# A change to a kernel

A Trainium2 kernel in Tile for eight cores. Each change is traced through the code before it is run; then its result is given, and at the end why.

## The inputs

From the reference program:

~~~python
D_MODEL = 2048
BATCH = 1
SEQ = 1024
DEPTH = 1
N_META = 16
MIX_WIDTH = D_MODEL
CONV_HEADS = 8
CONV_CH = MIX_WIDTH // 2
CONV_K = 31
POOL_WINDOWS = (2, 4, 8, 16)
POOL_GROUPS = len(POOL_WINDOWS)
POOL_CH = MIX_WIDTH - CONV_CH
POOL_GROUP_CH = POOL_CH // POOL_GROUPS
IN_COLS = 2 * CONV_CH + POOL_CH
N_EXPERT_GROUPS = 4
EXPERTS_PER_GROUP = 8
N_EXPERTS = N_EXPERT_GROUPS * EXPERTS_PER_GROUP
TOP_K = 2
EXPERT_HIDDEN = D_MODEL // 4
EXPERT_BLOCK = 128
DEEPNORM_ALPHA = (2.0 * DEPTH) ** 0.25
DEEPNORM_BETA = (8.0 * DEPTH) ** -0.25
LN_EPS = 1e-5
kernel_name = "hymba_conformer_pool_hmoe_deepnorm"
_first_inputs = setup_float32
_narrow_inputs = setup_float32
~~~

The reference program's inputs, by name, type and shape, before any split over the cores:

~~~text
x: bfloat16 [1, 1024, 2048]
meta_tokens: bfloat16 [16, 2048]
ln_in_g: bfloat16 [2048]
ln_in_b: bfloat16 [2048]
w_in: bfloat16 [1, 2048, 3072]
b_in: bfloat16 [1, 3072]
conv_w: bfloat16 [1, 31, 1, 1024]
conv_b: bfloat16 [1, 1024]
conv_ln_g: bfloat16 [1, 1024]
conv_ln_b: bfloat16 [1, 1024]
pool_w: bfloat16 [1, 4, 256, 256]
pool_b: bfloat16 [1, 4, 256]
pool_scale: bfloat16 [1, 1024]
w_out: bfloat16 [1, 2048, 2048]
b_out: bfloat16 [1, 2048]
ln_mix_g: bfloat16 [1, 2048]
ln_mix_b: bfloat16 [1, 2048]
router_group_w: bfloat16 [1, 2048, 4]
router_group_b: bfloat16 [1, 4]
router_expert_w: bfloat16 [1, 2048, 32]
router_expert_b: bfloat16 [1, 32]
w_gate: bfloat16 [1, 32, 2048, 512]
w_up: bfloat16 [1, 32, 2048, 512]
w_down: bfloat16 [1, 32, 512, 2048]
ln_ffn_g: bfloat16 [1, 2048]
ln_ffn_b: bfloat16 [1, 2048]
~~~

## The kernel

This version passes the check below. Parts that the changes do not touch are left out, as marked.

~~~python
import concourse.bass as bass
import concourse.tile as tile
from concourse import mybir
BF = mybir.dt.bfloat16
F32 = mybir.dt.float32
I32 = mybir.dt.int32
U32 = mybir.dt.uint32
ACT = mybir.ActivationFunctionType
ALU = mybir.AluOpType
GROUPS = [list(range(8))]
ALPHA = 2.0 ** 0.25
# ... lines 12 to 18 stand in the diff
        "conv_w": (None, None, None, cg),
        "conv_b": (None, cg),
# ... lines 21 to 29 stand in the diff
    shape = list(v.shape)
    shape[axis] = n
    return v.to_broadcast(shape)
def kernel(tc, ins, outs):
    nc = tc.nc
    out = outs[0]
    pid = nc.partition_id()
    half = pid // 4
    cg = pid % 4
    dram = tc.tile_pool(name="dram", bufs=1, space=bass.MemoryType.DRAM)
    arena_p = tc.tile_pool(name="arena", bufs=1)
    keep_p = tc.tile_pool(name="keep", bufs=1)
    with dram as dr, arena_p as arena, keep_p as keep:
        K = 1024
# ... lines 44 to 50 stand in the diff
        nc.scalar.dma_start(out=hx[14:30, 0, :], in_=ins["meta_tokens"][:, :])
        nc.scalar.dma_start(out=hx[0:30, 1, :], in_=ins["x"][0, 482:512, :])
        for i in range(4):
            nc.sync.dma_start(out=xt[i][:], in_=ins["x"][0, bass.ds(half * 512 + i * 128, 128), :])
        w_in = at([128, 3, 16, 256], BF, "w_in", 48 * K)
        for j in (0, 1, 2):
            for q in range(2):
                nc.sync.dma_start(
                    out=w_in[:, j, q * 8:(q + 1) * 8, :],
                    in_=ins["w_in"][0, q * 1024:(q + 1) * 1024, bass.ds(cg * 256 + j * 1024, 256)].rearrange("(k p) c -> p k c", p=128),
                )
        wo = [at([128, 4, 2048], BF, f"wo{q}", (96 + 16 * q) * K) for q in range(4)]
        ident = keep.tile([128, 128], BF, name="ident")
        nc.gpsimd.memset(ident[:], 1.0)
        nc.gpsimd.affine_select(out=ident[:], in_=ident[:], pattern=[[1, 128]], compare_op=ALU.is_equal, fill=0.0, base=0, channel_multiplier=-1)
        identf = keep.tile([128, 128], F32, name="identf")
        nc.vector.tensor_copy(identf[:], ident[:])
        ones = keep.tile([128, 128], BF, name="ones")
        nc.vector.memset(ones[:], 1.0)
        upper = keep.tile([128, 128], BF, name="upper")
# ... lines 71 to 78 stand in the diff
        nc.gpsimd.iota(iP[:], pattern=[[0, 1]], base=0, channel_multiplier=1, allow_small_or_imprecise_dtypes=True)
        tab = keep.tile([128, 8], F32, name="tab")
        for g in range(4):
            nc.vector.memset(tab[:, g:g + 1], 1.0 / (2 << g))
            nc.vector.memset(tab[:, g + 4:g + 5], 1.0 / (2 << g))
        tab2 = keep.tile([128, 8], F32, name="tab2")
        nc.vector.memset(tab2[:, 0:4], 0.0)
        nc.vector.memset(tab2[:, 4:8], 1.0)
        invw = keep.tile([128, 1], F32, name="invw")
        nc.vector.tensor_copy(invw[:], tab[:, bass.ds(pid, 1)])
        mpad = keep.tile([128, 1], F32, name="mpad")
        nc.vector.tensor_copy(mpad[:], tab2[:, bass.ds(pid, 1)])
        mixg = at([128, 2048], BF, "mixg", 24 * K)
        mixb = at([128, 2048], BF, "mixb", 28 * K)
        h1 = keep.tile([128, 2048], BF, name="h1")
        def rstd_of(pool, var, n, tag):
            r = pool.tile([128, 1], F32, name="rstd" + tag)
            t = pool.tile([128, 1], F32, name="vare" + tag)
            nc.vector.tensor_scalar(out=t[:n], in0=var, scalar1=EPS, scalar2=None, op0=ALU.add)
            nc.gpsimd.tensor_tensor(out=r[:n], in0=t[:n], in1=mhalf[:n], op=ALU.pow)
            return r
        def ln_stats(pool, src, n, tag):
            st = pool.tile([128, 4, 6], F32, name="st" + tag)
            for c in range(4):
                nc.vector.bn_stats(out=st[:n, c, :], in_=src[:n, c * 512:(c + 1) * 512])
            mv = pool.tile([128, 2], F32, name="mv" + tag)
            nc.vector.bn_aggr(out=mv[:n], in_=st[:n])
            return mv, rstd_of(pool, mv[:n, 1:2], n, tag)
        with tc.tile_pool(name="pa", bufs=1) as pa:
# ... lines 108 to 116 left out
            addrows("lig", ins["ln_in_g"][:], 16)
            addrows("lib", ins["ln_in_b"][:], 16)
            for j, nm in enumerate(("ba", "bg", "bu")):
                nc.sync.dma_start(out=rows[r0:r0 + 2, :], in_=ins["b_in"][0, bass.ds(cg * 256 + j * 1024, 256)].rearrange("(n p) -> n p", p=128))
                vec[nm] = r0
                r0 += 2
            addrows("cb", ins["conv_b"][0, :], 2)
            addrows("pb", ins["pool_b"][0, 0, :], 2)
            addrows("ps", ins["pool_scale"][0, :], 2)
            addrows("clg", ins["conv_ln_g"][0, :], 8)
            addrows("clb", ins["conv_ln_b"][0, :], 8)
            cw = pa.tile([32, 256], BF, name="cw")
            nc.scalar.dma_start(out=cw[0:31, :], in_=ins["conv_w"][0, :, 0, :])
            pw = pa.tile([128, 2, 256], BF, name="pw")
            nc.scalar.dma_start(out=pw[:], in_=ins["pool_w"][0, 0].rearrange("(k p) e -> p k e", p=128))
            cols = keep.tile([128, 64], F32, name="cols")
            cwT = pa.tile([128, 2, 32], BF, name="cwT")
            psA = tc.tile_pool(name="psA", bufs=2, space=bass.MemoryType.PSUM)
            with psA as ps:
                tp0 = ps.tile([128, 64], BF, name="tp0", tag="tp")
                nc.tensor.transpose(tp0[:], rows[:], ident[:64, :64])
                nc.vector.tensor_copy(cols[:], tp0[:])
                for ct in range(2):
                    tp1 = ps.tile([128, 32], BF, name="tp1", tag="tp")
                    nc.tensor.transpose(tp1[:, :31], cw[:31, ct * 128:(ct + 1) * 128], ident[:31, :31])
# ... lines 142 to 145 left out
                nc.vector.tensor_mul(pbs[:], cols[:, vec["pb"]:vec["pb"] + 2], cols[:, vec["ps"]:vec["ps"] + 2])
                diag = at([128, 2, 31, 128], BF, "diag", 32 * K)
                for ct in range(2):
                    nc.gpsimd.tensor_tensor(
                        out=diag[:, ct], in0=bcast(ident[:], 1, 31),
                        in1=bcast(cwT[:, ct, :31], 2, 128), op=ALU.mult)
                hsel = at([32, 2048], BF, "hsel", 132 * K)
                nc.vector.tensor_copy(hsel[:30].unsqueeze(1), hx[:30, bass.ds(half, 1), :])
                srcs = [(hsel, 30)] + [(xt[i], 128) for i in range(4)]
                for i, (t, n) in enumerate(srcs):
                    mv, rs = ln_stats(pa, t, n, f"f{i}")
                    nc.vector.tensor_scalar(out=t[:n], in0=t[:n], scalar1=mv[:n, 0:1], scalar2=rs[:n], op0=ALU.subtract, op1=ALU.mult)
                hT = at([128, 16, NT], BF, "hT", 72 * K)
                for kt in range(16):
                    tp = ps.tile([128, NT], BF, name="tpx", tag="tp")
                    ks = slice(kt * 128, (kt + 1) * 128)
                    nc.tensor.transpose(tp[:, 0:30], hsel[:30, ks], ident[:30, :30])
                    for i in range(4):
                        nc.tensor.transpose(tp[:, 30 + i * 128:158 + i * 128], xt[i][:, ks], ident[:])
                    if kt % 2 == 0:
                        nc.scalar.activation(hT[:, kt, :], tp[:], ACT.Identity, bias=col("lib", kt), scale=col("lig", kt))
                    else:
                        nc.vector.tensor_scalar(out=hT[:, kt, :], in0=tp[:], scalar1=col("lig", kt), scalar2=col("lib", kt), op0=ALU.mult, op1=ALU.add)
                NH = NT // 2
                def proj(j, ct):
                    p = ps.tile([128, 2, 512], F32, name="pj", tag="big")
                    for s in range(2):
                        for kt in range(16):
                            nc.tensor.matmul(p[:, s, :NH], lhsT=w_in[:, j, kt, ct * 128:(ct + 1) * 128],
                                             rhs=hT[:, kt, s * NH:(s + 1) * NH], start=(kt == 0), stop=(kt == 15))
# ... lines 176 to 179 left out
                for ct in range(2):
                    pg = proj(1, ct)
                    sig = pa.tile([128, 2, NH], BF, name="sig")
                    nc.scalar.activation(sig[:], pg[:, :, :NH], ACT.Sigmoid, bias=col("bg", ct))
                    pv = proj(0, ct)
                    v = pa.tile([128, NT], BF, name=f"v{ct}")
                    nc.vector.scalar_tensor_tensor(out=v[:].rearrange("p (a b) -> p a b", a=2), in0=pv[:, :, :NH], scalar=col("ba", ct), in1=sig[:], op0=ALU.add, op1=ALU.mult)
                    nc.vector.tensor_scalar(out=v[:, 0:14], in0=v[:, 0:14], scalar1=mpad[:], scalar2=None, op0=ALU.mult)
                    vt.append(v)
# ... lines 189 to 191 left out
                for ct in range(2):
                    pu = proj(2, ct)
                    u = pa.tile([128, NT], F32, name="u")
                    nc.scalar.activation(u[:].rearrange("p (a b) -> p a b", a=2), pu[:, :, :NH], ACT.Identity, bias=col("bu", ct))
                    cs = pa.tile([128, NT + 1], F32, name="cs")
                    nc.vector.memset(cs[:, 0:1], 0.0)
                    nc.vector.tensor_tensor_scan(out=cs[:, 1:NT + 1], data0=onesf[:], data1=u[:], initial=0.0, op0=ALU.mult, op1=ALU.add)
                    win = pa.tile([128, 512], F32, name="win")
                    nc.vector.tensor_tensor(out=win[:], in0=cs[:, 31:543], in1=cs[:, bass.ds(31 - wwin, 512)], op=ALU.subtract)
                    nc.vector.scalar_tensor_tensor(out=d[:, ct, :], in0=win[:], scalar=invw[:], in1=u[:, 30:], op0=ALU.mult, op1=ALU.subtract)
                for ct in range(2):
                    pc = ps.tile([128, 512], F32, name="pc", tag="c")
                    for k in range(31):
                        nc.tensor.matmul(pc[:], lhsT=diag[:, ct, k, :], rhs=vt[ct][:, k:k + 512], start=(k == 0), stop=(k == 30))
                    nc.scalar.activation(send[:, :, ct, :], pc[:].rearrange("p (s t) -> p s t", s=8), ACT.Identity, bias=col("cb", ct))
                for et in range(2):
                    pp = ps.tile([128, 512], F32, name="pp", tag="c")
                    for ct in range(2):
                        nc.tensor.matmul(pp[:], lhsT=pw[:, ct, et * 128:(et + 1) * 128], rhs=d[:, ct, :], start=(ct == 0), stop=(ct == 1))
                    nc.scalar.activation(send[:, :, 2 + et, :], pp[:].rearrange("p (s t) -> p s t", s=8), ACT.Identity, bias=pbs[:, et:et + 1], scale=col("ps", et))
            for q in range(4):
                nc.sync.dma_start(out=wo[q][:], in_=ins["w_out"][0, q * 512:(q + 1) * 512, :].rearrange("(k p) c -> p k c", p=128))
            xo = at([128, 2048], BF, "xo", 0)
            lig = at([128, 2048], BF, "ligb", 4 * K)
            lib = at([128, 2048], BF, "libb", 8 * K)
            bo = at([128, 2048], BF, "bob", 12 * K)
            res = at([128, 2048], F32, "res", 16 * K)
            nc.sync.dma_start(out=xo[0:64, :], in_=ins["x"][0, bass.ds(pid * 64, 64), :])
            nc.sync.dma_start(out=xo[64:128, :], in_=ins["x"][0, bass.ds(pid * 64 + 512, 64), :])
            nc.sync.dma_start(out=lig[:], in_=ins["ln_in_g"][:].unsqueeze(0).to_broadcast([128, 2048]))
            nc.sync.dma_start(out=lib[:], in_=ins["ln_in_b"][:].unsqueeze(0).to_broadcast([128, 2048]))
            nc.sync.dma_start(out=bo[:], in_=ins["b_out"][0:1, :].to_broadcast([128, 2048]))
            nc.sync.dma_start(out=mixg[:], in_=ins["ln_mix_g"][0:1, :].to_broadcast([128, 2048]))
            nc.sync.dma_start(out=mixb[:], in_=ins["ln_mix_b"][0:1, :].to_broadcast([128, 2048]))
            mvo, rso = ln_stats(pa, xo, 128, "o")
            nc.vector.tensor_scalar(out=res[:], in0=xo[:], scalar1=mvo[:, 0:1], scalar2=rso[:], op0=ALU.subtract, op1=ALU.mult)
            nc.gpsimd.tensor_mul(res[:], res[:], lig[:])
            nc.gpsimd.tensor_add(res[:], res[:], lib[:])
# ... lines 230 to 237 stand in the diff
                inc = cc.remote_dma_broadcast_einops(recv[:], send[:], remote_sem=s0, rearrange="R p S c t -> S p R c t")
                cc.wait_inc(s0, inc, acquire=[recv[:]])
            psB = tc.tile_pool(name="psB", bufs=1, space=bass.MemoryType.PSUM)
            with psB as ps:
                sq = at([128, 8, 128], BF, "sq", 80 * K)
                rv = recv[:].rearrange("p r c t -> p r (c t)")
                nc.vector.tensor_mul(sq[:], rv[:, :, 0:128], rv[:, :, 0:128])
                pst = ps.tile([128, 2, 128], F32, name="pst")
                rh = recv[:].rearrange("p (h g) c t -> p h g c t", h=2)
                sqh = sq[:].rearrange("p (h g) (c t) -> p h g c t", h=2, c=2)
                for w, src in enumerate((rh, sqh)):
                    for kt in range(8):
                        nc.tensor.matmul(pst[:, w, :], lhsT=ones[:], rhs=src[:, :, kt // 2, kt % 2, :], start=(kt == 0), stop=(kt == 7))
                mu = pa.tile([128, 128], F32, name="mu")
                nc.scalar.mul(mu[:], pst[:, 0, :], 1.0 / 1024)
                musq = pa.tile([128, 128], F32, name="musq")
                nc.vector.tensor_mul(musq[:], mu[:], mu[:])
                var = pa.tile([128, 128], F32, name="var")
                nc.vector.scalar_tensor_tensor(out=var[:], in0=pst[:, 1, :], scalar=1.0 / 1024, in1=musq[:], op0=ALU.mult, op1=ALU.subtract)
                nc.vector.tensor_scalar(out=var[:], in0=var[:], scalar1=0.0, scalar2=EPS, op0=ALU.max, op1=ALU.add)
                sd = pa.tile([128, 128], F32, name="sd")
                nc.scalar.activation(sd[:], var[:], ACT.Sqrt)
                rsd = pa.tile([128, 128], F32, name="rsd")
                nc.vector.reciprocal(rsd[:], sd[:])
                z = at([128, 2, 4, 2, 64], F32, "z", 72 * K)
                for h in range(2):
                    m_b = bcast(bcast(mu[:, h * 64:(h + 1) * 64], 1, 2), 1, 4)
                    r_b = bcast(bcast(rsd[:, h * 64:(h + 1) * 64], 1, 2), 1, 4)
                    nc.vector.tensor_tensor(out=z[:, h], in0=rh[:, h, :, 0:2, :], in1=m_b, op=ALU.subtract)
                    nc.vector.tensor_tensor(out=z[:, h], in0=z[:, h], in1=r_b, op=ALU.mult)
                yc = at([128, 8, 2, 64], BF, "yc", 82 * K)
                for kt in range(8):
                    nc.scalar.activation(yc[:, kt], z[:, :, kt // 2, kt % 2, :], ACT.Silu, bias=col("clb", kt), scale=col("clg", kt))
                yp = at([128, 4, 2, 2, 64], BF, "yp", 84 * K)
                for h in range(2):
                    nc.gpsimd.tensor_copy(yp[:, :, :, h, :], rh[:, h, :, 2:4, :])
                pm = [ps.tile([128, 512], F32, name=f"pm{n}") for n in range(4)]
                order = list(range(8, 16)) + list(range(8))
                for oi, kt in enumerate(order):
                    for n in range(4):
                        lhsT = yp[:, (kt - 8) // 2, kt % 2] if kt >= 8 else yc[:, kt]
                        nc.tensor.matmul(pm[n][:], lhsT=lhsT, rhs=wo[kt // 4][:, kt % 4, n * 512:(n + 1) * 512], start=(oi == 0), stop=(oi == 15))
                st = pa.tile([128, 4, 6], F32, name="stm")
                for n in range(4):
                    sl = slice(n * 512, (n + 1) * 512)
                    nc.vector.tensor_tensor(out=res[:, sl], in0=pm[n][:], in1=res[:, sl], op=ALU.add)
                    nc.vector.bn_stats(out=st[:, n, :], in_=res[:, sl])
                mvm = pa.tile([128, 2], F32, name="mvm")
                nc.vector.bn_aggr(out=mvm[:], in_=st[:])
# ... lines 287 to 296 stand in the diff
                nc.scalar.dma_start(out=rw[:, :, 4:36], in_=ins["router_expert_w"][0].rearrange("(k p) g -> p k g", p=128))
                rb = pa.tile([128, 36], BF, name="rb")
                nc.scalar.dma_start(out=rb[:, 0:4], in_=ins["router_group_b"][0:1, :].to_broadcast([128, 4]))
                nc.scalar.dma_start(out=rb[:, 4:36], in_=ins["router_expert_b"][0:1, :].to_broadcast([128, 32]))
                h1T = at([128, 16, 128], BF, "h1T", 76 * K)
                for q in range(2):
                    tq = ps.tile([128, 8, 128], BF, name="tq")
                    for k in range(8):
                        kt = q * 8 + k
                        nc.tensor.transpose(tq[:, k, :], h1[:, kt * 128:(kt + 1) * 128], ident[:])
                    nc.scalar.copy(h1T[:, q * 8:(q + 1) * 8, :], tq[:])
                plg = ps.tile([128, 36], F32, name="plg")
                for kt in range(16):
                    nc.tensor.matmul(plg[:], lhsT=h1T[:, kt, :], rhs=rw[:, kt, :], start=(kt == 0), stop=(kt == 15))
                lg = pa.tile([128, 40], F32, name="lg")
                nc.vector.memset(lg[:, 4:8], -1e30)
                nc.vector.tensor_tensor(out=lg[:, 0:4], in0=plg[:, 0:4], in1=rb[:, 0:4], op=ALU.add)
                nc.vector.tensor_tensor(out=lg[:, 8:40], in0=plg[:, 4:36], in1=rb[:, 4:36], op=ALU.add)
                gm = pa.tile([128, 8], F32, name="gm")
                gi = pa.tile([128, 8], U32, name="gi")
                nc.vector.max(out=gm[:], in_=lg[:, 0:8])
# ... lines 318 to 321 left out
                nc.vector.tensor_scalar(out=pen[:], in0=iR[:, 0:4], scalar1=gif[:], scalar2=-1e30, op0=ALU.not_equal, op1=ALU.mult)
                em = pa.tile([128, 4, 8], F32, name="em")
                nc.vector.tensor_tensor(out=em[:], in0=lg[:, 8:40].rearrange("p (a b) -> p a b", a=4), in1=bcast(pen[:], 2, 8), op=ALU.add)
                emf = em[:].rearrange("p a b -> p (a b)")
                et8 = pa.tile([128, 8], F32, name="et8")
                ei8 = pa.tile([128, 8], U32, name="ei8")
                nc.vector.max(out=et8[:], in_=emf)
                nc.vector.max_index(out=ei8[:], in_max=et8[:], in_values=emf)
                ef = pa.tile([128, 2], F32, name="ef")
                nc.vector.tensor_copy(ef[:], ei8[:, 0:2])
                ngm = pa.tile([128, 2], F32, name="ngm")
                nc.vector.tensor_scalar(out=ngm[:, 0:1], in0=gm[:, 0:1], scalar1=-1.0, scalar2=None, op0=ALU.mult)
                nc.vector.tensor_scalar(out=ngm[:, 1:2], in0=et8[:, 0:1], scalar1=-1.0, scalar2=None, op0=ALU.mult)
                eg = pa.tile([128, 4], F32, name="eg")
                gs = pa.tile([128, 1], F32, name="gs")
                nc.scalar.activation(eg[:], lg[:, 0:4], ACT.Exp, bias=ngm[:, 0:1], accum_out=gs[:])
                p2 = pa.tile([128, 1], F32, name="p2")
                nc.scalar.activation(p2[:], et8[:, 1:2], ACT.Exp, bias=ngm[:, 1:2])
                den = pa.tile([128, 1], F32, name="den")
                nc.vector.scalar_tensor_tensor(out=den[:], in0=p2[:], scalar=1.0, in1=gs[:], op0=ALU.add, op1=ALU.mult)
                g12 = pa.tile([128, 2], F32, name="g12")
                nc.vector.reciprocal(g12[:, 0:1], den[:])
# ... lines 344 to 351 stand in the diff
                GT = pa.tile([32, 128], F32, name="GT")
                nc.vector.tensor_copy(GT[:], pgt[:])
                GrT = keep.tile([32, 128], F32, name="GrT")
                with tc.collective(replica_groups=GROUPS, shared_outs=[GrT[:]], sems=1) as cc:
# ... lines 356 to 476 stand in the diff
            ev = at([128, 8, 2048], BF, "ev", 32 * K)
            with tc.collective(replica_groups=GROUPS, shared_outs=[ev[:]], sems=1) as cc:
                (s4,) = cc.sems
                inc = cc.remote_dma_broadcast_einops(ev[:], fin[:], remote_sem=s4, repeat="R p f -> S p R f")
                cc.wait_inc(s4, inc, acquire=[ev[:]])
            for h in range(2):
                nc.sync.dma_start(out=out[0, h * 512:(h + 1) * 512, :].rearrange("(r t) d -> t r d", r=8), in_=ev[h * 64:(h + 1) * 64, :, :])
~~~

## The check

Each version is built for the chip and then run in the instruction-level simulator with its race detector on. The run must end, and the outputs must be finite and agree with the reference within bounds. A version can fail by a data race, a semaphore race, a deadlock, NaN or inf, wrong values, a read of memory that it has not written, or a refusal by the build. The simulator fills memory that was never written with NaN and refuses most reads of bytes that still belong to an earlier tile. Tile gives a tile its slot at its first write; tiles of one tag take their slots in the order in which the code first writes them, while other ready work may be reordered; a deadlock over slots is found when the kernel is built. The race detector takes semaphore waits and drains, with what follows from them, as order. Queue order serves between TensorE's matmuls and transposes, except in the row-tile case below; on another engine it does not order a compute instruction's write after an earlier compute instruction's read, whatever the distance. It also counts as data races, when nothing orders them, two engines on one PSUM bank and 32-partition quadrant, reads included; two matmuls from different row tiles of one tiling mode into one bank and quadrant; and two Pool instructions in which different Q7 cores both read or both write the same 16 partitions, the cores being counted from each operand's start partition. A wait on an engine's compute instruction covers its earlier compute instructions. Most reads of SBUF or PSUM bytes last written under another tensor's name are refused, padding included.

## Change 1, to the kernel above

~~~diff
--- before.py
+++ after.py
@@ -12,7 +12,6 @@
 EPS = 1e-5
 HALO = 30
 NT = 512 + HALO
-NBLK = 2
 def input_shard_spec():
     cg = ("core_b", "hbm")
     return {
@@ -21,9 +20,6 @@
         "pool_w": (None, cg, None, None),
         "pool_b": (None, cg, None),
         "pool_scale": (None, cg),
-        "w_gate": (None, ("core_a", "core_b", "hbm"), None, None),
-        "w_up": (None, ("core_a", "core_b", "hbm"), None, None),
-        "w_down": (None, ("core_a", "core_b", "hbm"), None, None),
     }
 def bcast(ap, axis, n):
     v = ap.unsqueeze(axis)
@@ -44,7 +40,7 @@
         def at(shape, dt, name, off):
             return arena.tile(shape, dt, name=name, offset=off)
         hall = dr.tile([1024, 2048], BF, name="hall")
-        part = dr.tile([1152, 2048], BF, name="part")
+        part = [dr.tile([1024, 1024], BF, name=f"part{i}") for i in range(2)]
         xt = [at([128, 2048], BF, f"x{i}", 136 * K + 4 * K * i) for i in range(4)]
         hx = at([32, 2, 2048], BF, "hx", 152 * K)
         nc.vector.memset(hx[:, 0, :], 0.0)
@@ -71,8 +67,10 @@
         nc.gpsimd.affine_select(out=upper[:], in_=ones[:], pattern=[[1, 128]], compare_op=ALU.is_gt, fill=0.0, base=0, channel_multiplier=-1)
         mhalf = keep.tile([128, 1], F32, name="mhalf")
         nc.vector.memset(mhalf[:], -0.5)
-        it128 = keep.tile([128, 128], F32, name="it128")
-        nc.gpsimd.iota(it128[:], pattern=[[1, 128]], base=0, channel_multiplier=0, allow_small_or_imprecise_dtypes=True)
+        it256 = keep.tile([128, 256], BF, name="it256")
+        nc.gpsimd.iota(it256[:], pattern=[[1, 256]], base=0, channel_multiplier=0, allow_small_or_imprecise_dtypes=True)
+        itx = keep.tile([128, 32], F32, name="itx")
+        nc.gpsimd.iota(itx[:].rearrange("p (a b) -> p a b", a=8), pattern=[[1, 8], [8, 4]], base=0, channel_multiplier=0, allow_small_or_imprecise_dtypes=True)
         iR = keep.tile([128, 8], F32, name="iR")
         nc.gpsimd.iota(iR[:], pattern=[[1, 8]], base=0, channel_multiplier=0, allow_small_or_imprecise_dtypes=True)
         iP = keep.tile([128, 1], F32, name="iP")
@@ -230,8 +228,9 @@
             nc.vector.scalar_tensor_tensor(out=res[:], in0=res[:], scalar=ALPHA, in1=bo[:], op0=ALU.mult, op1=ALU.add)
             zt = at([128, 2048], BF, "zt", 92 * K)
             nc.gpsimd.memset(zt[:], 0.0)
-            for a in range(9):
-                nc.sync.dma_start(out=part[a * 128:(a + 1) * 128, :], in_=zt[:])
+            for hp in part:
+                for a in range(4):
+                    nc.sync.dma_start(out=hp[a * 256:(a + 1) * 256, :].rearrange("(p a) d -> p (a d)", p=128), in_=zt[:])
             recv = pa.tile([128, 8, 4, 64], BF, name="recv")
             with tc.collective(replica_groups=GROUPS, shared_outs=[recv[:]], sems=1) as cc:
                 (s0,) = cc.sems
@@ -287,10 +286,13 @@
                 rsm = rstd_of(pa, mvm[:, 1:2], 128, "m")
                 nc.vector.scalar_tensor_tensor(out=res[:], in0=res[:], scalar=mvm[:, 0:1], in1=mixg[:], op0=ALU.subtract, op1=ALU.mult)
                 nc.vector.scalar_tensor_tensor(out=h1[:], in0=res[:], scalar=rsm[:], in1=mixb[:], op0=ALU.mult, op1=ALU.add)
-                with tc.collective(replica_groups=GROUPS, shared_outs=[hall[:]], sems=1) as cc:
-                    (s1,) = cc.sems
-                    inc = cc.remote_dma_broadcast_einops(hall[:], h1[:], remote_sem=s1, repeat="R p f -> S (R p) f")
-                    cc.wait_inc(s1, inc, acquire=[hall[:]])
+                def ag_h1(q):
+                    hv = hall[:, :].rearrange("(r q) f -> r q f", r=8)[:, q * 64:(q + 1) * 64, :]
+                    with tc.collective(replica_groups=GROUPS, shared_outs=[hv], sems=1) as cc:
+                        (s1,) = cc.sems
+                        inc = cc.remote_dma_broadcast_einops(hv, h1[q * 64:(q + 1) * 64, :], remote_sem=s1, repeat="R p f -> S R p f")
+                        cc.wait_inc(s1, inc, acquire=[hv])
+                ag_h1(0)
                 rw = pa.tile([128, 16, 36], BF, name="rw")
                 with nc.allow_non_contiguous_dma("router weights"):
                     nc.scalar.dma_start(out=rw[:, :, 0:4], in_=ins["router_group_w"][0].rearrange("(k p) g -> p k g", p=128))
@@ -344,8 +346,8 @@
                 nc.vector.tensor_mul(g12[:, 1:2], g12[:, 0:1], p2[:])
                 G = pa.tile([128, 32], F32, name="G")
                 G2 = pa.tile([128, 32], F32, name="G2")
-                nc.vector.tensor_scalar(out=G[:], in0=it128[:, 0:32], scalar1=ef[:, 0:1], scalar2=g12[:, 0:1], op0=ALU.is_equal, op1=ALU.mult)
-                nc.vector.tensor_scalar(out=G2[:], in0=it128[:, 0:32], scalar1=ef[:, 1:2], scalar2=g12[:, 1:2], op0=ALU.is_equal, op1=ALU.mult)
+                nc.vector.tensor_scalar(out=G[:], in0=itx[:], scalar1=ef[:, 0:1], scalar2=g12[:, 0:1], op0=ALU.is_equal, op1=ALU.mult)
+                nc.vector.tensor_scalar(out=G2[:], in0=itx[:], scalar1=ef[:, 1:2], scalar2=g12[:, 1:2], op0=ALU.is_equal, op1=ALU.mult)
                 nc.vector.tensor_add(G[:], G[:], G2[:])
                 pgt = ps.tile([32, 128], F32, name="pgt")
                 nc.tensor.transpose(pgt[:], G[:], identf[:])
@@ -356,121 +358,202 @@
                     (s2,) = cc.sems
                     inc = cc.remote_dma_broadcast_einops(GrT[:], GT[:], remote_sem=s2, rearrange="R (S e) t -> S (R e) t", sizes={"e": 4})
                     cc.wait_inc(s2, inc, acquire=[GrT[:]])
-        with tc.tile_pool(name="pb", bufs=2) as pb, tc.tile_pool(name="psC", bufs=1, space=bass.MemoryType.PSUM) as ps:
-            slots = [0, 1, 2, 3, 4, 5, 6, 7, 8, 9, 0, 1]
-            wt = []
+                ag_h1(1)
+        with tc.tile_pool(name="pb", bufs=1) as pb, tc.tile_pool(name="psC", bufs=1, space=bass.MemoryType.PSUM) as ps:
+            S = {}
+            for i in (3, 2, 5, 0, 6, 7, 8, 1, 4):
+                S[i] = at([128, 8192], BF, f"slot{i}", 16 * i * K)
+            def load(nm, e, slot):
+                k = 4 if nm == "w_down" else 16
+                v = S[slot][:].rearrange("p (k f) -> p k f", k=k)
+                nc.sync.dma_start(out=v, in_=ins[nm][0, bass.ds(pid + 8 * e, 1)].rearrange("o (k p) f -> p (o k) f", p=128))
+                return v
+            wg, wu, wd = [None] * 4, [None] * 4, [None] * 4
+            wg[0] = load("w_gate", 0, 3)
+            wu[0] = load("w_up", 0, 2)
+            wg[1] = load("w_gate", 1, 5)
+            wu[1] = load("w_up", 1, 0)
+            wg[2] = load("w_gate", 2, 6)
+            wu[2] = load("w_up", 2, 7)
+            wg[3] = load("w_gate", 3, 8)
+            wu[3] = load("w_up", 3, 1)
+            wd[0] = load("w_down", 0, 4)
+            def small(shape, name, dt=F32):
+                return keep.tile(shape, dt, name=name)
+            pgr = ps.tile([128, 8, 4], F32, name="pgr", tag="tp", bufs=2)
+            nc.tensor.transpose(pgr[:].rearrange("p a b -> p (a b)"), GrT[:], identf[:32, :32])
+            maskf = small([128, 8, 4], "maskf")
+            nc.vector.tensor_scalar(out=maskf[:], in0=pgr[:], scalar1=0.0, scalar2=None, op0=ALU.is_gt)
+            maskb = small([128, 32], "maskb", BF)
+            nc.vector.tensor_copy(maskb[:], maskf[:].rearrange("p a b -> p (a b)"))
+            ppx = ps.tile([128, 2, 8, 4], F32, name="ppx", tag="tp", bufs=2)
+            nc.tensor.matmul(ppx[:, 1].rearrange("p a b -> p (a b)"), lhsT=ones[:], rhs=maskb[:], start=True, stop=True)
+            nc.tensor.matmul(ppx[:, 0].rearrange("p a b -> p (a b)"), lhsT=upper[:], rhs=maskb[:], start=True, stop=True)
+            tot = small([128, 4, 8], "tot")
+            nc.vector.tensor_copy(tot[:], ppx[:, 1].rearrange("p r e -> p e r"))
+            incl = small([128, 4, 9], "incl")
+            nc.vector.memset(incl[:, :, 0:1], 0.0)
             for e in range(4):
-                ws = []
-                for j, nm in enumerate(("w_gate", "w_up", "w_down")):
-                    off = slots[e * 3 + j] * 16 * K
-                    if j < 2:
-                        t = at([128, 16, 512], BF, f"{nm}{e}", off)
-                        nc.sync.dma_start(out=t[:], in_=ins[nm][0, e].rearrange("(k p) f -> p k f", p=128))
-                    else:
-                        t = at([128, 4, 2048], BF, f"{nm}{e}", off)
-                        nc.sync.dma_start(out=t[:], in_=ins[nm][0, e].rearrange("(k p) f -> p k f", p=128))
-                    ws.append(t)
-                wt.append(ws)
-            pgr = ps.tile([128, 32], F32, name="pgr", tag="tp", bufs=2)
-            nc.tensor.transpose(pgr[:], GrT[:], identf[:32, :32])
-            Gr = keep.tile([128, 8, 4], F32, name="Gr")
-            nc.vector.tensor_copy(Gr[:].rearrange("p a b -> p (a b)"), pgr[:])
-            maskf = keep.tile([128, 8, 4], F32, name="maskf")
-            nc.vector.tensor_scalar(out=maskf[:], in0=Gr[:], scalar1=0.0, scalar2=None, op0=ALU.is_gt)
-            maskb = keep.tile([128, 32], BF, name="maskb")
-            nc.vector.tensor_copy(maskb[:], maskf[:].rearrange("p a b -> p (a b)"))
-            ppx = ps.tile([128, 2, 32], F32, name="ppx", tag="tp", bufs=2)
-            nc.tensor.matmul(ppx[:, 0, :], lhsT=upper[:], rhs=maskb[:], start=True, stop=True)
-            nc.tensor.matmul(ppx[:, 1, :], lhsT=ones[:], rhs=maskb[:], start=True, stop=True)
-            tot = keep.tile([128, 8, 4], F32, name="tot")
-            nc.vector.tensor_copy(tot[:].rearrange("p a b -> p (a b)"), ppx[:, 1, :])
-            base = keep.tile([128, 9, 4], F32, name="base")
-            nc.vector.memset(base[:, 0, :], 0.0)
-            for r in range(8):
-                nc.vector.tensor_add(base[:, r + 1, :], base[:, r, :], tot[:, r, :])
-            pos = keep.tile([128, 8, 4], F32, name="pos")
-            nc.vector.tensor_tensor(out=pos[:], in0=ppx[:, 0, :].rearrange("p (a b) -> p a b", a=8), in1=base[:, 0:8, :], op=ALU.add)
-            mm = keep.tile([128, 8, 4], F32, name="mm")
-            nc.vector.tensor_scalar(out=mm[:], in0=maskf[:], scalar1=-4096.0, scalar2=4096.0, op0=ALU.mult, op1=ALU.add)
-            nc.vector.tensor_add(pos[:], pos[:], mm[:])
-            vals = keep.tile([128, 4, 8, 5], BF, name="vals")
-            nc.vector.tensor_copy(vals[:, :, :, 0], bcast(iP[:].to_broadcast([128, 8]), 1, 4))
-            nc.vector.tensor_copy(vals[:, :, :, 1], bcast(iR[:], 1, 4))
-            nc.vector.tensor_copy(vals[:, :, :, 2], Gr[:].rearrange("p r e -> p e r"))
-            nc.vector.tensor_tensor(out=vals[:, :, :, 3], in0=Gr[:].rearrange("p r e -> p e r"), in1=vals[:, :, :, 2], op=ALU.subtract)
-            nc.vector.memset(vals[:, :, :, 4], 1.0)
-            def block(e, b):
-                wg, wu, wd = wt[e]
-                oh = pb.tile([128, 8, 128], BF, name="oh")
-                pe_ = pos[:, :, e]
-                if b:
-                    pe2 = pb.tile([128, 8], F32, name="pe2")
-                    nc.vector.tensor_scalar(out=pe2[:], in0=pe_, scalar1=-128.0 * b, scalar2=None, op0=ALU.add)
-                    pe_ = pe2[:]
-                nc.vector.tensor_tensor(out=oh[:], in0=bcast(it128[:], 1, 8), in1=bcast(pe_, 2, 128), op=ALU.is_equal)
-                pix = ps.tile([128, 5], F32, name="pix", tag="tp", bufs=2)
+                nc.vector.tensor_tensor_scan(out=incl[:, e, 1:9], data0=ones[:, 0:8], data1=tot[:, e, :], initial=0.0, op0=ALU.mult, op1=ALU.add)
+            pos = small([128, 8, 4], "pos")
+            nc.vector.tensor_tensor(out=pos[:], in0=ppx[:, 0], in1=incl[:, :, 0:8].rearrange("p e r -> p r e"), op=ALU.add)
+            nc.vector.scalar_tensor_tensor(out=pos[:], in0=maskf[:], scalar=-4096.0, in1=pos[:], op0=ALU.mult, op1=ALU.add)
+            nc.vector.tensor_scalar(out=pos[:], in0=pos[:], scalar1=4096.0, scalar2=None, op0=ALU.add)
+            cnt = small([1, 4], "cnt")
+            nc.vector.tensor_copy(cnt[:], incl[0:1, :, 8])
+            cmax = small([1, 1], "cmax")
+            nc.vector.tensor_reduce(out=cmax[:], in_=cnt[:], axis=mybir.AxisListType.X, op=ALU.max)
+            cmi = small([1, 1], "cmi", I32)
+            nc.vector.tensor_scalar(out=cmi[:], in0=cmax[:], scalar1=255.0, scalar2=None, op0=ALU.add)
+            gtok = small([128, 8], "gtok")
+            nc.vector.tensor_reduce(out=gtok[:], in_=pgr[:], axis=mybir.AxisListType.X, op=ALU.add)
+            vals = small([128, 8, 5], "vals", BF)
+            nc.gpsimd.tensor_copy(vals[:, :, 0], iP[:].to_broadcast([128, 8]))
+            nc.gpsimd.tensor_copy(vals[:, :, 1], iR[:])
+            nc.gpsimd.memset(vals[:, :, 4], 1.0)
+            nc.vector.tensor_copy(vals[:, :, 2], gtok[:])
+            nc.vector.tensor_tensor(out=vals[:, :, 3], in0=gtok[:], in1=vals[:, :, 2], op=ALU.subtract)
+            xT = [pb.tile([128, 16, 256], BF, name=f"xT{e}") if e < 2 else at([128, 16, 256], BF, f"xT{e}", (128 + 8 * e) * K) for e in range(4)]
+            hb = pb.tile([128, 4, 4, 256], BF, name="hb")
+            rf = small([1, 2, 4], "rf")
+            ri = small([1, 2, 4], "ri", I32)
+            gidx = small([128, 4, 2], "gidx", U32)
+            sidx = small([128, 4, 2], "sidx", U32)
+            gate = small([128, 4, 2], "gate")
+            ET = mybir.EngineType
+            def counts():
+                nc.vector.tensor_scalar(out=rf[:, 0, :], in0=cnt[:], scalar1=1.0, scalar2=256.0, op0=ALU.max, op1=ALU.min)
+                nc.vector.tensor_scalar(out=rf[:, 1, :], in0=cnt[:], scalar1=128.0, scalar2=511.0, op0=ALU.is_gt, op1=ALU.mult)
+                nc.vector.tensor_scalar(out=rf[:, 1, :], in0=rf[:, 1, :], scalar1=1.0, scalar2=None, op0=ALU.add)
+                nc.vector.tensor_copy(ri[:], rf[:])
+            def gather(e):
+                oh = pb.tile([128, 8, 256], BF, name="oh", tag="xg", bufs=3)
                 for r in range(8):
-                    nc.tensor.matmul(pix[:], lhsT=oh[:, r, :], rhs=vals[:, e, r, :], start=(r == 0), stop=(r == 7))
-                ix = pb.tile([128, 5], F32, name="ix")
-                nc.vector.tensor_copy(ix[:], pix[:])
-                tok = pb.tile([128, 1], F32, name="tok")
-                nc.vector.scalar_tensor_tensor(out=tok[:], in0=ix[:, 1:2], scalar=128.0, in1=ix[:, 0:1], op0=ALU.mult, op1=ALU.add)
-                gidx = pb.tile([128, 1], U32, name="gidx")
-                nc.vector.tensor_copy(gidx[:], tok[:])
-                inv = pb.tile([128, 1], F32, name="inv")
-                nc.vector.tensor_scalar(out=inv[:], in0=ix[:, 4:5], scalar1=-1.0, scalar2=1.0, op0=ALU.mult, op1=ALU.add)
-                off = pb.tile([128, 1], F32, name="off")
-                nc.vector.scalar_tensor_tensor(out=off[:], in0=iP[:], scalar=1024.0, in1=inv[:], op0=ALU.add, op1=ALU.mult)
-                sidx = pb.tile([128, 1], U32, name="sidx")
-                nc.vector.tensor_tensor(out=sidx[:], in0=tok[:], in1=off[:], op=ALU.add)
-                gate = pb.tile([128, 1], F32, name="gate")
-                nc.vector.tensor_tensor(out=gate[:], in0=ix[:, 2:3], in1=ix[:, 3:4], op=ALU.add)
-                xg = pb.tile([128, 2048], BF, name="xg")
-                nc.gpsimd.indirect_dma_start(out=xg[:], out_offset=None, in_=hall[:, :], in_offset=bass.IndirectOffsetOnAxis(ap=gidx[:], axis=0))
-                xT = pb.tile([128, 16, 128], BF, name="xT")
-                for q in range(2):
-                    tq = ps.tile([128, 8, 128], BF, name="tq2", tag="tp", bufs=2)
-                    for k in range(8):
-                        kt = q * 8 + k
-                        nc.tensor.transpose(tq[:, k, :], xg[:, kt * 128:(kt + 1) * 128], ident[:])
-                    nc.vector.tensor_copy(xT[:, q * 8:(q + 1) * 8, :], tq[:])
-                pg = ps.tile([128, 4, 128], F32, name="pg")
-                pu = ps.tile([128, 4, 128], F32, name="pu")
-                for (pp, w) in ((pg, wg), (pu, wu)):
-                    for m in range(4):
-                        for kt in range(16):
-                            nc.tensor.matmul(pp[:, m, :], lhsT=w[:, kt, m * 128:(m + 1) * 128], rhs=xT[:, kt, :], start=(kt == 0), stop=(kt == 15))
-                sg = pb.tile([128, 4, 128], F32, name="sg")
-                nc.scalar.activation(sg[:], pg[:], ACT.Silu)
-                hb = pb.tile([128, 4, 128], BF, name="hb")
-                nc.vector.tensor_tensor(out=hb[:], in0=pu[:], in1=sg[:], op=ALU.mult)
-                y = pb.tile([128, 2048], BF, name="y")
-                for n in range(4):
-                    py = ps.tile([128, 512], F32, name="py", bufs=4)
-                    for k in range(4):
-                        nc.tensor.matmul(py[:], lhsT=hb[:, k, :], rhs=wd[:, k, n * 512:(n + 1) * 512], start=(k == 0), stop=(k == 3))
-                    if n % 2:
-                        nc.scalar.activation(y[:, n * 512:(n + 1) * 512], py[:], ACT.Identity, scale=gate[:])
-                    else:
-                        nc.vector.tensor_scalar(out=y[:, n * 512:(n + 1) * 512], in0=py[:], scalar1=gate[:], scalar2=None, op0=ALU.mult)
-                nc.gpsimd.indirect_dma_start(out=part[:, :], out_offset=bass.IndirectOffsetOnAxis(ap=sidx[:], axis=0), in_=y[:], in_offset=None,
-                                             oob_is_err=True, compute_op=ALU.add)
-            for e in range(4):
-                for b in range(NBLK):
-                    block(e, b)
-        with tc.tile_pool(name="pc", bufs=1) as pc:
+                    nc.vector.tensor_scalar(out=oh[:, r, :], in0=it256[:], scalar1=pos[:, r, e:e + 1], scalar2=None, op0=ALU.is_equal)
+                pix = ps.tile([128, 2, 8], F32, name="pix", tag="tp", bufs=2)
+                for b in range(2):
+                    for r in range(8):
+                        nc.tensor.matmul(pix[:, b, 0:5], lhsT=oh[:, r, b * 128:(b + 1) * 128], rhs=vals[:, r, :], start=(r == 0), stop=(r == 7))
+                ix = pb.tile([128, 2, 5], F32, name="ix", bufs=2)
+                nc.vector.tensor_copy(ix[:], pix[:, :, 0:5])
+                tok = pb.tile([128, 2], F32, name="tok", bufs=2)
+                nc.vector.scalar_tensor_tensor(out=tok[:], in0=ix[:, :, 1], scalar=128.0, in1=ix[:, :, 0], op0=ALU.mult, op1=ALU.add)
+                nc.vector.tensor_copy(gidx[:, e, :], tok[:])
+                inv = pb.tile([128, 2], F32, name="inv", bufs=2)
+                nc.vector.tensor_scalar(out=inv[:], in0=ix[:, :, 4], scalar1=-4096.0, scalar2=4096.0, op0=ALU.mult, op1=ALU.add)
+                nc.vector.tensor_tensor(out=sidx[:, e, :], in0=tok[:], in1=inv[:], op=ALU.add)
+                nc.vector.tensor_tensor(out=gate[:, e, :], in0=ix[:, :, 2], in1=ix[:, :, 3], op=ALU.add)
+                for b in range(2):
+                    xg = pb.tile([128, 2048], BF, name="xg", tag="xg", bufs=3)
+                    nc.gpsimd.indirect_dma_start(out=xg[:], out_offset=None, in_=hall[:, :], in_offset=bass.IndirectOffsetOnAxis(ap=gidx[:, e, b:b + 1], axis=0))
+                    for q in range(2):
+                        tq = ps.tile([128, 8, 128], BF, name="tq2", tag="tp", bufs=2)
+                        for k in range(8):
+                            kt = q * 8 + k
+                            nc.tensor.transpose(tq[:, k, :], xg[:, kt * 128:(kt + 1) * 128], ident[:])
+                        if q:
+                            nc.scalar.copy(xT[e][:, q * 8:(q + 1) * 8, b * 128:(b + 1) * 128], tq[:])
+                        else:
+                            nc.vector.tensor_copy(xT[e][:, q * 8:(q + 1) * 8, b * 128:(b + 1) * 128], tq[:])
+            def moe(late):
+                counts()
+                sh, sh2 = [], []
+                for e in range(4):
+                    n = nc.values_load(ri[0:1, 0, e:e + 1], engines=[ET.PE], min_val=1, max_val=256)
+                    r = nc.tensor.shape_register(e)
+                    nc.tensor.move_shape([r], [[(1, n)]])
+                    sh.append(r)
+                    n2 = nc.values_load(ri[0:1, 1, e:e + 1], engines=[ET.PE, ET.DVE, ET.Activation], min_val=1, max_val=512)
+                    regs = []
+                    for eng in (nc.tensor, nc.vector, nc.scalar):
+                        r = eng.shape_register(4 + e)
+                        eng.move_shape([r], [[(1, n2)]])
+                        regs.append(r)
+                    sh2.append(regs)
+                for e in range(4):
+                    gather(e)
+                for e in range(4):
+                    for m2 in range(2):
+                        pp = []
+                        for wx in (wg[e], wu[e]):
+                            p = ps.tile([128, 2, 256], F32, name="pgu", tag="mm", bufs=6)
+                            for mi in range(2):
+                                m = m2 * 2 + mi
+                                for kt in range(16):
+                                    o, x = p[:, mi, :], xT[e][:, kt, :]
+                                    if kt:
+                                        o, x = o.shape_from_register(sh[e]), x.shape_from_register(sh[e])
+                                    nc.tensor.matmul(o, lhsT=wx[:, kt, m * 128:(m + 1) * 128], rhs=x, start=(kt == 0), stop=(kt == 15))
+                            pp.append(p)
+                        sg = pb.tile([128, 2, 256], BF, name="sg", bufs=2)
+                        nc.scalar.activation(sg[:], pp[0][:], ACT.Silu)
+                        nc.vector.tensor_tensor(out=hb[:, e, 2 * m2:2 * m2 + 2, :], in0=pp[1][:], in1=sg[:], op=ALU.mult)
+                    if e < 2:
+                        late(e)
+                for h in range(2):
+                    for e in range(4):
+                        for b in range(2):
+                            yb = xT[b][:, 4 * e:4 * e + 4, :].rearrange("p a c -> p (a c)")
+                            pe, dv, ac = sh2[e]
+                            for n in range(2):
+                                c = (2 * h + n) * 512
+                                p = ps.tile([128, 512], F32, name="py", tag="mm", bufs=6)
+                                for k in range(4):
+                                    o, x = p[:], wd[e][:, k, c:c + 512]
+                                    if b:
+                                        o, x = o.shape_from_register(pe), x.shape_from_register(pe)
+                                    nc.tensor.matmul(o, lhsT=hb[:, e, k, b * 128:(b + 1) * 128], rhs=x, start=(k == 0), stop=(k == 3))
+                                src, dst = p[:], yb[:, n * 512:(n + 1) * 512]
+                                if n:
+                                    if b:
+                                        src, dst = src.shape_from_register(ac), dst.shape_from_register(ac)
+                                    nc.scalar.activation(dst, src, ACT.Identity, scale=gate[:, e, b:b + 1])
+                                else:
+                                    if b:
+                                        src, dst = src.shape_from_register(dv), dst.shape_from_register(dv)
+                                    nc.vector.tensor_scalar(out=dst, in0=src, scalar1=gate[:, e, b:b + 1], scalar2=None, op0=ALU.mult)
+                            nc.gpsimd.indirect_dma_start(out=part[h][:, :], out_offset=bass.IndirectOffsetOnAxis(ap=sidx[:, e, b:b + 1], axis=0),
+                                                         in_=yb, in_offset=None, bounds_check=1023, oob_is_err=False)
+            def late(e):
+                if e == 0:
+                    wd[1] = load("w_down", 1, 3)
+                    wd[2] = load("w_down", 2, 2)
+                else:
+                    wd[3] = load("w_down", 3, 5)
+            big = nc.values_load(cmi[0:1, 0:1], min_val=0, max_val=1279)
+            with tc.If(big > 511):
+                with tc.For_i(0, big // 256 - 1, 1):
+                    moe(late)
+                    load("w_gate", 0, 3)
+                    load("w_up", 0, 2)
+                    load("w_gate", 1, 5)
+                    nc.vector.tensor_scalar(out=cnt[:], in0=cnt[:], scalar1=-256.0, scalar2=None, op0=ALU.add)
+                    nc.vector.tensor_scalar(out=pos[:], in0=pos[:], scalar1=-256.0, scalar2=None, op0=ALU.add)
+            moe(late)
+        with tc.tile_pool(name="pc", bufs=1) as pc, tc.tile_pool(name="psD", bufs=1, space=bass.MemoryType.PSUM) as ps:
             ffng = pc.tile([128, 2048], BF, name="ffng")
             ffnb = pc.tile([128, 2048], BF, name="ffnb")
             nc.sync.dma_start(out=ffng[:], in_=ins["ln_ffn_g"][0:1, :].to_broadcast([128, 2048]))
             nc.sync.dma_start(out=ffnb[:], in_=ins["ln_ffn_b"][0:1, :].to_broadcast([128, 2048]))
-            ys = pc.tile([128, 2048], BF, name="ys")
-            with tc.collective(replica_groups=GROUPS, shared_outs=[ys[:]], shared_ins=[part[:]], sems=1) as cc:
-                (s3,) = cc.sems
-                inc = cc.remote_dma_broadcast_einops(ys[:], part[0:1024, :], remote_sem=s3, reduce="R (S t) d -> S t d", op=ALU.add)
-                cc.wait_inc(s3, inc, acquire=[ys[:]], acquire_for_writing=[part[:]])
             r2 = pc.tile([128, 2048], F32, name="r2")
-            nc.vector.scalar_tensor_tensor(out=r2[:], in0=h1[:], scalar=ALPHA, in1=ys[:], op0=ALU.mult, op1=ALU.add)
-            mv2, rs2 = ln_stats(pc, r2, 128, "z")
+            stz = pc.tile([128, 4, 6], F32, name="stz")
+            for h in range(2):
+                ys = at([128, 8, 1024], BF, f"ys{h}", (96 + 16 * h) * K)
+                with tc.collective(replica_groups=GROUPS, shared_outs=[ys[:]], shared_ins=[part[h][:]], sems=1) as cc:
+                    (s3,) = cc.sems
+                    inc = cc.remote_dma_broadcast_einops(ys[:], part[h][:, :], remote_sem=s3, rearrange="R (S t) d -> S t R d")
+                    cc.wait_inc(s3, inc, acquire=[ys[:]])
+                for n in range(2):
+                    p = ps.tile([128, 512], F32, name="psum", bufs=4)
+                    for r in range(8):
+                        nc.tensor.matmul(p[:], lhsT=ident[:], rhs=ys[:, r, n * 512:(n + 1) * 512], start=(r == 0), stop=(r == 7))
+                    c = 2 * h + n
+                    sl = slice(c * 512, (c + 1) * 512)
+                    nc.vector.scalar_tensor_tensor(out=r2[:, sl], in0=h1[:, sl], scalar=ALPHA, in1=p[:], op0=ALU.mult, op1=ALU.add)
+                    nc.vector.bn_stats(out=stz[:, c, :], in_=r2[:, sl])
+            mv2 = pc.tile([128, 2], F32, name="mv2")
+            nc.vector.bn_aggr(out=mv2[:], in_=stz[:])
+            rs2 = rstd_of(pc, mv2[:, 1:2], 128, "z")
             nc.vector.scalar_tensor_tensor(out=r2[:], in0=r2[:], scalar=mv2[:, 0:1], in1=ffng[:], op0=ALU.subtract, op1=ALU.mult)
             fin = pc.tile([128, 2048], BF, name="fin")
             nc.vector.scalar_tensor_tensor(out=fin[:], in0=r2[:], scalar=rs2[:], in1=ffnb[:], op0=ALU.mult, op1=ALU.add)
~~~

### Trace

1. The hunks, in order.
 - `NBLK` goes, and the three expert weights leave the shard spec, so each core sees all 32 experts.
 - `part` becomes two DRAM tiles `[1024,1024]`.
 - `it128` becomes `it256` (BF, 512 B), and `itx` `[128,32]` is new.
 - Zeroing of `part` is rewritten.
 - The `hall` gather is split in two by `ag_h1(q)`.
 - `G`/`G2` compare with `itx`.
 - The expert phase is rewritten: nine 16 KiB slots, PSUM tags `tp` (2) and `mm` (6), SBUF tag `xg` (3), shape registers 0..7, an If with a For_i, and plain scatter.
 - The tail uses `ys0`/`ys1` at 96K and 112K, the identity-matmul sum, and pool `psD`.

2. Expert ownership. `pattern=[[1, 8], [8, 4]]` puts a+8b at column 4a+b. GT's `"R (S e) t"` with e=4 sends column 4a+b to core a as local b. Core pid loads `bass.ds(pid + 8 * e, 1)`, which is expert pid+8e. Column 4·3+2 holds 19, and core 3's third load is 3+16=19. The two agree.

3. The scatter lost `compute_op=ALU.add`. Can one token be written twice by one core? `pen` puts -1e30 on all but one group, so both chosen experts lie in 8g..8g+7. Core pid owns pid+8e, exactly one per group. Two experts of one group are therefore on different cores, and each token appears at most once per core. The sum of `pgr` over e (`gtok`) is then that token's single gate. Closed.

4. Positions. `incl[:, :, 0:1]` is zeroed and the scan fills 1..8, so 0:8 is exclusive and 8 the total. `pos` = rank - 4096·mask + 4096: a selected token keeps its rank and the rest exceed 4095. `it256` holds 0..255, all exact in bf16. A count of 300 gives cmi=555 and 555//256-1=1 loop trip, then the final `moe` on `pos`-256. A count of 1024 gives 1279//256-1=3 trips; unselected positions fall only to 3328. A count of 256 gives 511, which is not above 511, so no loop.

5. Empty rows. With ix4=0, tok=0 and inv=4096, gidx=0 is a valid row and sidx=4096 exceeds `bounds_check=1023` with `oob_is_err=False`, so it is dropped. Valid rows get inv=0. Repeated 4096 entries write nothing, so the Trainium skill's rule on unique destination indices in one scatter is kept by the landed rows. Rows never written stay at the zeros from `zt`: four writes of 256 rows, each partition taking 2·1024 elements, cover 1024 rows.

6. Short matmuls. With n=40, kt=0 writes all 256 columns with start and kt=1..15 add to 40. Does `sg` read unwritten PSUM? Columns 40..255 hold the kt=0 product, so they are finite. The mi=1 start clears bits over the bank, but mi=0 is already finished; the Trainium skill's PSUM page says that start clears bits and not data, and that the stop flag has no effect. The unfinished columns feed only `hb` columns of dropped rows.

7. Down projection. For b=1 and count at most 128, n2=1: all four k use one column, and the copy reads that column alone. The scatter then reads all of `yb`. Its other bytes were written by `gather` in the same tile, `xT[b]`, and are finite; those rows are dropped. For count 129, n2=512 and everything is computed. b=0 is always full.

8. `yb` overwrites `xT[0]` and `xT[1]`. All gate/up matmuls precede it in program order and Tile tracks the overlap. At h=1 the same bytes wait for the h=0 scatter. Chunk e uses 4e..4e+3, so e=3 ends at 16.

9. Weight slots. `late(0)` reuses 3 and 2 (wg0, wu0) after expert 0; `late(1)` reuses 5 (wg1) after expert 1. The views are of the same tiles, so names agree. The loop tail reloads exactly 3, 2 and 5, after the down matmuls read them. Slot 4 (`wd[0]`) is untouched, as are 0, 6, 7, 8 and 1.

10. PSUM. `tp` is two banks and `mm` six, eight in all; `pgu` is 2·256·4 = 2048 B, one bank. Is there a slot cycle? `pgr`, `ppx`, then `pix` needs one of the two freed; `pgr`'s last reader `gtok` needs only `pgr`. `mm` holds two tiles per m2 round. `pix` groups run one after another. In tag `xg`, `oh` is freed by matmuls and `xg` by transposes, none needing a later tile of the tag. Readers of `pp[0]` (ScalarE) and `pp[1]` (VectorE) are in different banks.

11. SBUF in bytes. The arena reaches 160K (xT3 at 152K, 8 KiB) = 163840. `pb`: xT0/xT1 16384, hb 8192, xg 12288, sg 2048, small tiles about 300, total 39212. Visible `keep`: h1 4096, other early tiles about 2900, new small ones about 1000, near 8000. The sum is about 211050 against about 212,800, leaving about 1.7 KiB. Where `onesf` (2168 B as fp32) lives is not printed. It is used only in the `pa` phase, and the printed lines show no overflow. In the `pa` phase `keep` gains `itx` and small tiles but loses `Gr`, `mm` and a wider `vals`, so that sum hardly moves.

12. Arena overlaps. Slot 4 (64-80K) waits for `z` and `h1T`; slot 5 for `zt`, `yc`, `yp`; slots 6..8 and xT2/xT3 for `wo`. None of those old users needs the new loads. `ys0`/`ys1` (16 KiB each) cover slots 6 and 7 after their last matmuls; `ev` ends at 64K. No cycle appears.

13. Collectives. `hv` is `[8,64,2048]` per half, and q=0 and q=1 cover all 128 rows per core. `gather` reads all of `hall`, hence depends on both acquires. `"R (S t) d -> S t R d"` fills `ys` `[128,8,1024]`. `acquire_for_writing` is gone: does anything rewrite `part` afterwards? Nothing does. Whether the builder insists on it for `shared_ins` cannot be seen.

14. Tiles such as `xT` and `hb` may be first written inside the If. If it is skipped, the final `moe` calls `counts`, `gather` and every write again before reading, so contents hold. Register bounds also hold: n is clamped to 1..256 and n2 is 1 or 512, within the loads' limits.

15. Operands. Pool touches only SBUF in the `vals` copies, starting at partition 0. The tail's `scalar_tensor_tensor` takes one PSUM input. The mixed bf16/fp32 scan writes fp32. No line shows an illegal operand.

16. Weighing. No certain fault was found. The riskiest new access is the plain scatter with partly computed `yb`; it closes by one expert per group per core and by `bounds_check=1023`. Remaining doubts are the builder's handling of shape registers inside the loop, the narrow SBUF margin and the dropped acquire. The forecast is that it passes.

Verdict before the run: it passes the check (chance of passing: 72 in 100).

### Result

The version passed the check.

## Why change 1 passed

A near version read memory that it had not written, or went out of bounds:

~~~text
concourse.bass_interp.WorkerFailure: Worker process crashed during simulation: 1 (exit code 1), 2 (exit code 1), 3 (exit code 1), 4 (exit code 1), 5 (exit code 1), 6 (exit code 1), 7 (exit code 1), 8 (exit code 1)
Worker 1 raised RuntimeError: Attempt to read data for sbuf tensor yb_3419 (id: 230) accessed memory that's potentially conflicting with
- xg_2800 (line 447, id: 219)
(The other workers' errors are in this exception's `raised`, and on stderr.)
~~~

From that version to this one:

~~~diff
--- before.py
+++ after.py
@@ -489,10 +489,10 @@
                         nc.scalar.activation(sg[:], pp[0][:], ACT.Silu)
                         nc.vector.tensor_tensor(out=hb[:, e, 2 * m2:2 * m2 + 2, :], in0=pp[1][:], in1=sg[:], op=ALU.mult)
-                    if e == 0:
-                        late()
+                    if e < 2:
+                        late(e)
                 for h in range(2):
                     for e in range(4):
                         for b in range(2):
-                            yb = pb.tile([128, 1024], BF, name="yb", tag="xg", bufs=3)
+                            yb = xT[b][:, 4 * e:4 * e + 4, :].rearrange("p a c -> p (a c)")
                             pe, dv, ac = sh2[e]
                             for n in range(2):
@@ -514,9 +514,11 @@
                                     nc.vector.tensor_scalar(out=dst, in0=src, scalar1=gate[:, e, b:b + 1], scalar2=None, op0=ALU.mult)
                             nc.gpsimd.indirect_dma_start(out=part[h][:, :], out_offset=bass.IndirectOffsetOnAxis(ap=sidx[:, e, b:b + 1], axis=0),
-                                                         in_=yb[:], in_offset=None, bounds_check=1023, oob_is_err=False)
-            def late():
-                wd[1] = load("w_down", 1, 3)
-                wd[2] = load("w_down", 2, 2)
-                wd[3] = load("w_down", 3, 5)
+                                                         in_=yb, in_offset=None, bounds_check=1023, oob_is_err=False)
+            def late(e):
+                if e == 0:
+                    wd[1] = load("w_down", 1, 3)
+                    wd[2] = load("w_down", 2, 2)
+                else:
+                    wd[3] = load("w_down", 3, 5)
             big = nc.values_load(cmi[0:1, 0:1], min_val=0, max_val=1279)
             with tc.If(big > 511):
~~~

The easiest place to break is the short second block. With a count of at most 128, `n2` is 1, so for `b=1` each copy into `yb` writes one column per 512, yet the scatter reads all 1024 columns.

This stays legal because `yb = xT[b][:, 4 * e:4 * e + 4, :].rearrange("p a c -> p (a c)")` is a view of a tile that `gather` fills completely in every `moe`. The uncomputed columns therefore hold finite data under the same tensor's name. Their rows carry `sidx` 4096 and are dropped by `bounds_check=1023, oob_is_err=False`.

The near version made `yb` a new tile of tag `xg`. Its message says a read of `yb_3419` touched memory still conflicting with `xg_2800`. The message does not name the instruction, but the only reader of `yb` is the scatter, and for `b=0` both copies fill all 1024 columns, so the refused read is a `b=1` scatter after one-column writes. The other lines that differ move the load of `wd[3]` into slot 5 behind expert 1, whose `wg[1]` lies there; the message is not about them. The deciding rule is the checker's: SBUF bytes last written under another tensor's name may as a rule not be read by a scatter, even when their rows would be dropped.

Plain writing instead of adding is safe because each core owns one expert per group, and `pen` confines both choices of a token to one group.

On a chip. No chip run of this version is shown, and a pass in the simulator leaves that open.

The trace in hindsight. The forecast was right. Step 7 decided it: it followed `n2=1` to one written column per half of `yb` and closed it with the fill of the same tile by `gather`. Step 16 credits the scatter's safety to the single expert per group and `bounds_check=1023`; the line that prevents the near version's failure is the one in step 7.

The result settles three open doubts for the build: the shape registers inside the loop's body were accepted, the SBUF total of step 11 fits, and the collective without `acquire_for_writing` was accepted. Step 11 could not place `onesf`, whose tile is in left-out lines. Whether the If was taken in the run is not printed.

To carry over. When a register shortens the writes to a tile but a later DMA reads it whole, check that every byte read was last written under that tensor's name, even for rows that a bounds check drops.
